# A change to a kernel

A Trainium2 kernel in raw Bass. Each change is traced through the code before it is run; then its result is given, and at the end why.

## The inputs

From the reference program:

~~~python
D_MODEL = 1024
BATCH = 1
SEQ = 256
DEPTH = 2
N_MEM = 256
EPS = 1e-6
A_WIDTH = D_MODEL // 2
A_CONV = 3
B_HEADS = 8
B_HEAD_DIM = D_MODEL // (2 * B_HEADS)
DILATED_PATTERN = ((128, 1), (512, 4), (2048, 16))
C_HEADS = 8
C_HEAD_DIM = D_MODEL // C_HEADS
C_CONV = 4
C_CHUNK = 64
X_HEADS = 4
X_HEAD_DIM = 64
D_FF = 2816
N_EXPERTS = 8
TOP_K = 2
D_FF_EXPERT = D_FF // 2
N_EVEN = (DEPTH + 1) // 2
N_ODD = DEPTH // 2
N_META = 16
BLOCK = 128
D_INNER = 2 * D_MODEL
SSD_HEAD_DIM = 64
SSD_HEADS = D_INNER // SSD_HEAD_DIM
SSD_GROUPS = 8
SSD_HEADS_PER_GROUP = SSD_HEADS // SSD_GROUPS
SSD_STATE = 128
CONV_WIDTH = 4
CONV_DIM = D_INNER + 2 * SSD_GROUPS * SSD_STATE
ATTN_HEAD_DIM = 64
ATTN_Q_HEADS = D_MODEL // ATTN_HEAD_DIM
ATTN_KV_HEADS = ATTN_Q_HEADS // 4
ATTN_REP = ATTN_Q_HEADS // ATTN_KV_HEADS
D_ATTN = ATTN_Q_HEADS * ATTN_HEAD_DIM
D_KV = ATTN_KV_HEADS * ATTN_HEAD_DIM
WINDOW = 128
ROPE_THETA = 10000.0
N_BRANCH = 2
D_FF_2 = 4 * D_MODEL
def setup_inputs(seed=0):
    out = dict(first_inputs(seed))
    for name, value in second_inputs(seed + 1).items():
        if name != "x":
            out[name + "_2"] = value
    return out
def setup_inputs(seed=0):
    import zlib
    import numpy as np
    out = dict(_drawn_inputs(seed))
    spreads = {}
    factors = {'norm_xattn': 8.0,
     'ev_k_norm': 2.894,
     'xa_q_norm': 2.935,
     'norm1_g_2': 3.955,
     'b_gate_2': 8.0,
     'conv_b_2': 8.0,
     'd_skip_2': 64.0,
     'ssd_norm_g_2': 5.996,
     'q_norm_g_2': 8.0,
     'k_norm_g_2': 8.0,
     'sinks_2': 26.243,
     'norm2_g_2': 2.953}
    for name, (base, spread) in spreads.items():
        noise = np.random.default_rng([zlib.crc32(name.encode()), seed]).standard_normal(out[name].shape)
        drawn = base * np.exp(spread * noise) if base else spread * noise
        out[name] = jnp.asarray(drawn.astype(out[name].dtype))
    for name, factor in factors.items():
        out[name] = (out[name] * factor).astype(out[name].dtype)
    return out
~~~

## The kernel

This version passes the check below. Parts that the changes do not touch are left out, as marked.

~~~python
from contextlib import ExitStack
import numpy as np
import concourse.bass as bass
from concourse import mybir
F32 = mybir.dt.float32
F32R = mybir.dt.float32r
U32 = mybir.dt.uint32
ALU = mybir.AluOpType
ACT = mybir.ActivationFunctionType
AX_X = mybir.AxisListType.X
P = 128
D = 1024
# ... lines 13 to 157 left out
    for seg, after in zip(order, order[1:] + [None]):
        seg.after = after
# ... lines 160 to 175 left out
    a.after, b.after = b, seg.after
# ... lines 177 to 192 left out
    at, out = 0, {}
# ... lines 194 to 199 left out
        self.sem, self.base = sem, 0
    def at(self, n):
        return self.base + n
# ... lines 203 to 206 left out
        self.sem, self.count = sem, 0
# ... lines 208 to 244 left out
        first = nc.lookup_mloc(self.router).addr + 4 * KD * N_EXPERTS
# ... lines 246 to 269 left out
        self.ps = ctx.enter_context(nc.psum_tensor("ps", [P, 8, 512], F32))
# ... lines 271 to 276 left out
    def par(self, name, first=0, n=1):
        at = self.par_at[name][0] + first
# ... lines 279 to 281 left out
    def con(self, name, first=0, n=None, rows=P):
        at, size = self.con_at[name]
# ... lines 284 to 329 left out
def rest_slot(p, dve, seg, j, i):
# ... lines 331 to 333 left out
    high, low = (half[seg.buf[j]][:, 0:cols] for half in p.split_of(seg))
    dve.tensor_tensor(low, p.ring[:, s, 0:cols], high.bitcast(F32),
# ... lines 336 to 345 left out
def gemm(p, name, xs, T, act_unit=None, dve_unit=None, signals=(), pair=lambda j: j % 2, before=None,
         act_late=None, dve_late=None, beside=None, first=0, lead=None, lead_parts=None):
# ... lines 348 to 422 left out
def keep_clock(p, pe, n, bank=6):
# ... lines 424 to 449 left out
def norm(p, src, gain, gain0, T):
    pairs = [slice(k, k + 2) for k in range(0, KD, 2)]
    n = len(pairs)
    x_high, x_low = p.halves(T)
    sums, means, roots, normed, high, low = (p.counted(s) for s in ("sums_ready", "means_ready", "roots_ready", "normed", "high_ready", "low_ready"))
# ... lines 455 to 465 left out
    def _(dve):
# ... lines 467 to 474 left out
        for c, ks in enumerate(pairs):
            dve.wait_ge(high.sem, high.at(c + 1))
            dve.tensor_tensor(x_low[:, ks], p.u[:, ks, 0:T], x_high[:, ks].bitcast(F32), ALU.subtract).then_inc(low.sem, 1)
    for s, m in ((sums, 1), (means, 1), (roots, 1), (normed, n), (high, n), (low, n)):
        s.close(m)
    return [(x_high, x_low)]
def unit_lead(p, pe, seg, bank, x, T, middle):
# ... lines 482 to 484 left out
    high, low = p.counted("high_ready"), p.counted("low_ready")
    pe.wait_ge(p.unit_free, seg.unit_base - 1)
    pe.wait_ge(p.rounded, seg.slot_base + s + 1)
    for part in range(KD // 2):
# ... lines 489 to 497 left out
    for part in range(KD // 2):
        pe.wait_ge(low.sem, low.at(part + 1 - KD // 2))
# ... lines 500 to 509 left out
    for part in range(KD // 2):
# ... lines 511 to 540 left out
def opening(p, x_tok, mem_tok, meta_tok, mem_x, memory, work):
    T = SEQ
# ... lines 543 to 571 left out
    def _(act):
# ... lines 573 to 585 left out
        for c in range(4):
            ks = slice(2 * c, 2 * c + 2)
# ... lines 588 to 590 left out
    def _(dve):
# ... lines 592 to 605 left out
        for c in range(4):
            ks = slice(2 * c, 2 * c + 2)
# ... lines 608 to 612 left out
    q, k, v, v_mem, v_tok, gains, q_scale, fill, conv, cat, at = work
    opening_products(p, mem_x, memory, q, k, v, v_mem, v_tok, at)
    opening_attention(p, q, k, v_mem, v_tok, gains, q_scale, fill, conv, cat, mem_x[0], at)
def opening_products(p, mem_x, memory, q, k, v, v_mem, v_tok, at):
    T = SEQ
    seg = p.plan["open"][0]
    N = len(seg.units)
    mem_sq, at = p.area(at, KD, T)
    mem_n, at = p.area(at, 2, 2, T)
    sq = p.work[:, 0:8 * T].rearrange("p (b k t) -> p b k t", b=4, k=2)
    rstd = p.rstd[:, 0:T]
    squares, sums, means, roots, normed, high, low = (p.counted(s) for s in (
# ... lines 625 to 628 left out
    def _(pe):
# ... lines 630 to 640 left out
        for j in range(N):
            act_in = p.halves(T) if j < 6 else mem_x[j // 2 - 3]
            if j in (6, 8):
                pe.wait_ge(low.sem, low.at(2 * j - 8))
            unit_high(p, pe, seg, j, 2 * (j % 2), act_in, T, cs=(0,))
# ... lines 646 to 668 left out
            unit_high(p, pe, seg, j, 2 * (j % 2), act_in, T, cs=(1,))
            unit_low(p, pe, seg, j, 2 * (j % 2), act_in, T)
    @p.block.scalar
    def _(act):
# ... lines 673 to 682 left out
        def high_part(i):
            ks = slice(2 * (i % 4), 2 * (i % 4) + 2)
            act.wait_ge(normed.sem, normed.at(i + 1))
            act.activation(mem_x[i // 4][0][:, ks], mem_n[:, i % 2], ACT.Copy).then_inc(high.sem, 1)
        for j in range(N):
            round_slot(p, act, *next_slot(seg, j, 0))
            if j == 0:
                for c in range(4):
                    ks = slice(2 * c, 2 * c + 2)
# ... lines 692 to 704 left out
    def _(dve):
# ... lines 706 to 710 left out
        def low_part(i):
            ks = slice(2 * (i % 4), 2 * (i % 4) + 2)
            dve.wait_ge(high.sem, high.at(i + 1))
            dve.tensor_tensor(mem_x[i // 4][1][:, ks], mem_n[:, i % 2], mem_x[i // 4][0][:, ks].bitcast(F32), ALU.subtract).then_inc(low.sem, 1)
        for j in range(N):
# ... lines 716 to 722 left out
            if 1 <= j <= 4:
                for i in (2 * j - 2, 2 * j - 1):
                    if i >= 2:
                        dve.wait_ge(low.sem, low.at(i - 1))
# ... lines 727 to 729 left out
    for c, n in ((squares, 4), (sums, 1), (means, 1), (roots, 1), (normed, 8), (high, 8), (low, 8)):
# ... lines 731 to 736 left out
def opening_attention(p, q, k, v_mem, v_tok, gains, q_scale, fill, conv, cat, split, at):
    T = SEQ
    seg, opened, after = p.plan["fill"][0], p.plan["open"][0], p.plan["ev_out"][0]
    probs, at = p.area(at, 4, T)
    turned_p, at = p.area(at, 3, 2, P)
    small, at = p.area(at, 4, 8)
    masked, at = p.area(at, 3, T)
    rows, at = p.area(at, T)
    rows = rows[0:16]
    picks, at = p.area(at, 16 * 64)
# ... lines 747 to 759 left out
    def item(i):
        h, t = i // 2, i % 2
        lo = 64 * (h % 2)
        return h, t, lo, slice(t * P, (t + 1) * P)
# ... lines 764 to 772 left out
    def _(pe):
        x = p.halves(T)
        def quarter(j, part):
            c = (part // 2,)
            if part % 2 == 0:
                unit_high(p, pe, seg, j, j % 2, x, T, cs=c, apart=False)
            else:
                unit_low(p, pe, seg, j, j % 2, x, T, cs=c, apart=False)
# ... lines 781 to 810 left out
        for part in range(4):
# ... lines 812 to 818 left out
        for part in range(2):
# ... lines 820 to 822 left out
        for i in range(N + 4):
# ... lines 824 to 833 left out
            if N <= i < N + 2:
# ... lines 835 to 838 left out
                unit_high(p, pe, after, 0, SCORE, split, T, part=slice(0, 6), cs=(i - N,))
# ... lines 840 to 843 left out
        unit_high(p, pe, after, 0, SCORE, split, T, part=slice(6, 8))
        unit_low(p, pe, after, 0, SCORE, split, T)
        for j in range(1, 4):
            unit_high(p, pe, after, j, 0 if j % 2 else SCORE, split, T)
            unit_low(p, pe, after, j, 0 if j % 2 else SCORE, split, T)
# ... lines 849 to 905 left out
    def _(dve):
        mark, sem = p.dve_steps.mark, p.dve_steps.sem
# ... lines 908 to 932 left out
        def cat_low_part(u):
            v = slice(2 * u, 2 * u + 2)
# ... lines 935 to 1012 left out
    T = src.shape[-1]
# ... lines 1014 to 1019 left out
def residual_low(p, dve, j, gain, g0, src=None):
    src = p.h1 if src is None else src
    T = src.shape[-1]
    high, low = p.counted("residual_high"), p.counted("residual_low")
# ... lines 1024 to 1027 left out
    ins.then_inc(low.sem, 1)
# ... lines 1029 to 1031 left out
def cross_attention(p, layer, late=None):
    T, X = SEQ, X_HEADS
    q_seg, o_seg = p.plan[f"xa_q{layer}"][0], p.plan[f"xa_o{layer}"][0]
    at = p.a0 + 12032
    q, at = p.area(at, 2, T)
    q_sq, at = p.area(at, 2, T)
    probs, at = p.area(at, X, 2, T)
    turned_p, at = p.area(at, X, 2, T)
    out, at = p.split_area(at, 2, T)
    small, at = p.area(at, 5, X, 2)
    q_scale, at = p.area(at, 2, X)
    spare, at = p.area(at, 4)
    peak, bias, den, inv = (small[:, i] for i in range(4))
    keys, values = p.mem_k[:, 2 * layer:2 * layer + 2], p.mem_v[:, 2 * layer:2 * layer + 2]
    low, squares = p.counted("residual_low"), p.counted("residual_squares")
# ... lines 1047 to 1053 left out
    def _(pe):
# ... lines 1055 to 1061 left out
        for part in range(3):
            pe.wait_ge(low.sem, low.at(part - 3))
            unit_high(p, pe, q_seg, 0, Q, x, T, part=slice(2 * part, 2 * part + 2))
            if part:
                row_squares(part - 1)
        unit_low(p, pe, q_seg, 0, Q, x, T, part=slice(0, 6))
        row_squares(2)
        pe.wait_ge(low.sem, low.at(0))
        unit_high(p, pe, q_seg, 0, Q, x, T, part=slice(6, 8))
        unit_low(p, pe, q_seg, 0, Q, x, T, part=slice(6, 8))
# ... lines 1072 to 1128 left out
        bank = p.ps[:, Q:Q + 2, 0:T]
# ... lines 1130 to 1219 left out
def residual_parts(p, pe, part):
    low = p.counted("residual_low")
    pe.wait_ge(low.sem, low.at(part - 3))
def gated_hidden(p, gate, silu, prod, unit_base, chunk):
    r = p.rstd[:, 0:SEQ]
    scaled, gated, product, high, low = (p.counted(s) for s in ("gate_scaled", "gate_ready", "product_ready", "high_ready", "low_ready"))
# ... lines 1226 to 1237 left out
    def dve_late(dve, u, j):
        dve.wait_ge(high.sem, u + high.at(1))
        dve.tensor_tensor(chunk(1, u, j), prod[:, j % 2], chunk(0, u, j).bitcast(F32), ALU.subtract).then_inc(low.sem, 1)
    return act_unit, dve_unit, act_late, dve_late
def hidden_low(p, chunks, per):
    low = p.counted("low_ready")
    def before(pe, i, j, n):
        if i == 0 and j == 0 and n % per == 0:
            pe.wait_ge(low.sem, low.at((n - chunks) // per + 1))
    return before
def dense_ffn(p):
    T, kt = SEQ, D_FF // P
    hidden, at = p.split_area(p.a0, kt, T)
    silu, at = p.area(at, 2, T)
    prod, at = p.area(at, 2, T)
    gate, at = p.area(at, 2, T)
    first = p.plan["ff_gu"][0]
# ... lines 1255 to 1265 left out
    padded, at = p.area(at, 4, T + 3)
    acc, at = p.area(at, 4, T)
# ... lines 1268 to 1296 left out
def layer_odd(p):
    T, H, M, n = SEQ, C_HEADS, 2 * C_HEADS, DELTA_CHUNK
# ... lines 1299 to 1301 left out
    raw, at = p.area(p.a0, 24, T)
    gB, at = p.area(at, H, 2, n)
    DT, at = p.area(at, M, n)
    NT, at = p.area(at, M, n)
    attn, at = p.area(at, M, n)
# ... lines 1307 to 1330 left out
    S, _ = p.area(at_s, H, n)
# ... lines 1332 to 1338 left out
    y_split = [p.arena_r[:, o:o + 8 * T].rearrange("p (k t) -> p k t", t=T) for o in (p.a0 + 24 * T + 3 * M * n, at + 2 * H * n)]
    decays = gB[:, :, 1]
    seg, after = p.plan["od_in"][0], p.plan["od_out"][0]
# ... lines 1342 to 1357 left out
    z_raw, z_in, w_raw, w_in, s_raw, s_in, o_raw, o_sq_ok, og_ok = (p.counted(s) for s in (
        "values_ready", "values_taken", "key_weights_ready", "key_weights_taken", "state_ready", "state_taken", "outputs_ready",
        "output_squares_ready", "outputs_gated"))
    sums, means, roots, inverse, spread, y_ok, high, low = (p.counted(s) for s in (
        "sums_ready", "means_ready", "roots_ready", "inverse_ready", "spread_ready", "heads_scaled", "high_ready", "low_ready"))
    block = lambda b: slice(64 * b, 64 * b + 64)
    group = lambda g: slice(G * g, G * g + G)
    half = lambda a: slice(8 * a, 8 * a + 8)
# ... lines 1366 to 1368 left out
    strip = lambda i: slice(32 * i, 32 * i + 32)
    sums_at = lambda c: p.ps[:, (6, 3)[c], (2 + c) * n:(3 + c) * n]
    OUT = (6, 4, 0, 6)
# ... lines 1372 to 1396 left out
    def _(pe):
# ... lines 1398 to 1454 left out
        for j in range(1, U):
            unit_high(p, pe, seg, j, 2 * (j % 2), x, T, cs=(0,))
            beside(j)
            unit_high(p, pe, seg, j, 2 * (j % 2), x, T, cs=(1,))
            unit_low(p, pe, seg, j, 2 * (j % 2), x, T)
        def pairs(a):
            for m in range(8 * a, 8 * a + 8):
                for b in range(2):
                    yield m, block(b), slice(64 * b, 64 * b + 64)
# ... lines 1464 to 1480 left out
                mm = pe.matmul(bank8(4 + a)[r, m % 8], X[r, m], Um[r, m] if l else eye(r), start=True, stop=True)
            mm.then_inc(xu_ok.sem, 1)
        def turn(i):
            if i == 0:
                pe.wait_ge(conved.sem, conved.at(CONV))
                pe.wait_ge(attn_ok.sem, attn_ok.at(4))
            if i >= 2:
                pe.wait_ge(taken.sem, taken.at(i - 1))
            src = vT if i < 4 else kT
            for m in range(G * (i % 4), G * (i % 4) + G):
                mm = pe.transpose(bank4(6 + i % 2)[:, m % G], src[:, m], p.con("ident"))
            mm.then_inc(turned.sem, 1)
        for l in range(L):
            for a in range(2):
                level_x(l, a)
            for a in range(2):
                level_update(l, a)
                if 1 <= l <= 4:
                    turn(2 * (l - 1) + a)
        for a in range(2):
            pe.wait_ge(t_ok.sem, t_ok.at(2 * L - 1 + a))
            for m in range(8 * a, 8 * a + 8):
                mm = pe.matmul(bank8(a)[64:P, m % 8], NT[0:64, m, 64:P], Tm[0:64, m], start=True, stop=True)
            mm.then_inc(y_raw.sem, 1)
        for a in range(2):
            pe.wait_ge(y_in.sem, y_in.at(a + 1))
            pe.wait_ge(u_ok.sem, u_ok.at(2 * L - 1 + a))
            for m in range(8 * a, 8 * a + 8):
                mm = pe.matmul(bank8(2 + a)[0:64, m % 8], Y[64:P, m], full[64:P, m, 64:P], start=True, stop=True)
            mm.then_inc(corner.sem, 1)
        def heads(a):
            return [(h, h % 4, 2 * h) for h in range(4 * a, 4 * a + 4)]
        pe.wait_ge(taken.sem, taken.at(8))
        pe.wait_ge(zero_ok.sem, zero_ok.at(1))
        for a in range(2):
            pe.wait_ge(full_ok.sem, full_ok.at(a + 1))
            for h, i, m in heads(a):
                mm = pe.matmul(bank4(a)[:, i], full[:, m], v_tok[:, m], start=True, stop=True)
            mm.then_inc(z_raw.sem, 1)
            for h, i, m in heads(a):
                mm = pe.matmul(bank4(4 + a)[:, i], kb[:, h], full[:, m + 1], start=True, stop=True)
            mm.then_inc(w_raw.sem, 1)
        for a in range(2):
            pe.wait_ge(z_in.sem, z_in.at(a + 1))
            for h, i, m in heads(a):
                mm = pe.matmul(bank4(6 + a)[:, i], kd[:, h], z0[:, h], start=True, stop=True)
            mm.then_inc(s_raw.sem, 1)
        for a in range(2):
            for h, i, m in heads(a):
                mm = pe.matmul(bank4(2 + a)[:, i], z0[:, h], attn[:, m], start=True, stop=True)
            mm.then_inc(o_raw.sem, 1)
        def row_sums(c):
            pe.wait_ge(o_sq_ok.sem, o_sq_ok.at(2 * c + 2))
            for h, i, r in strips:
                mm = pe.matmul(sums_at(c)[strip(i)], p.con("whole_col", 15 - r, 32), o_sq[c][:, h], start=(r == 0), stop=(r == 1))
            mm.then_inc(sums.sem, 1)
        def spread_rows(c):
            pe.wait_ge(inverse.sem, inverse.at(c + 1))
            for h, i, r in strips:
                pick = p.con("ident", first=32 * i + r, n=1)[strip(i)].to_broadcast([32, P])
                mm = pe.matmul(bank4(i)[:, 2 * c + r], pick, rows[strip(i), c * n:(c + 1) * n], start=True, stop=True)
                if r and i % 2:
                    mm.then_inc(spread.sem, 1)
        for a in range(2):
            pe.wait_ge(w_in.sem, w_in.at(a + 1))
            pe.wait_ge(s_in.sem, s_in.at(a + 1))
            for h, i, m in heads(a):
                pe.matmul(bank4(a)[:, i], full[:, m + 1], v_tok[:, m + 1], start=True, stop=False)
                mm = pe.matmul(bank4(a)[:, i], w[:, h], S[:, h], start=False, stop=True)
            mm.then_inc(z_raw.sem, 1)
            if a == 0:
                row_sums(0)
        pe.wait_ge(qd_ok.sem, qd_ok.at(1))
        for a in range(2):
            pe.wait_ge(z_in.sem, z_in.at(3 + a))
            for h, i, m in heads(a):
                pe.matmul(bank4(4 + a)[:, i], S[:, h], decays[:, h], start=True, stop=False)
                mm = pe.matmul(bank4(4 + a)[:, i], z1[:, h], attn[:, m + 1], start=False, stop=True)
            mm.then_inc(o_raw.sem, 1)
            if a == 0:
# ... lines 1561 to 1584 stand in the diff
        def convolve(j):
            bank = p.ps[:, 2 * (j % 2):2 * (j % 2) + 2, 0:T]
            b = 2 * (j % 2)
            act.activation(padded[:, b:b + 2, 3:3 + T], bank, ACT.Copy)
            for c in range(2):
                ins = act.activation(acc[:, b + c], bank[:, c], ACT.Copy, scale=p.par("od_conv", 3 * 24 + weight_chunk(j) + c))
            ins.then_inc(p.unit_free, 1)
        def silu(j):
            b = 2 * (j % 2)
            act.wait_ge(step.sem, step.at(6 * j + 6))
            act.activation(raw[:, 2 * j:2 * j + 2], acc[:, b:b + 2], ACT.Silu).then_inc(conved.sem, 1)
        def square(j):
            if j >= 4:
                act.wait_ge(ssk_ok.sem, ssk_ok.at(1))
            act.wait_ge(conved.sem, conved.at(j + 1))
            act.activation(sq[:, j % 4], raw[:, 2 * j:2 * j + 2], ACT.Square).then_inc(squared.sem, 1)
        for j in range(U):
            round_slot(p, act, *next_slot(seg, j, 0))
            if j == 0:
                act.wait_ge(small_in.sem, small_in.at(1))
                act.activation(beta, pair[:, 0], ACT.Sigmoid)
                act.activation(na, p.par("od_a_log", 0, H), ACT.Exp)
                act.wait_ge(args.sem, args.at(1))
                act.activation(temps[:, 1], temps[:, 1], ACT.Exp).then_inc(tables.sem, 1)
            if j == 1:
                act.wait_ge(args.sem, args.at(2))
                act.activation(temps[:, 3], temps[:, 2], ACT.Ln).then_inc(tables.sem, 1)
            if 1 <= j <= CONV:
                silu(j - 1)
            if 2 <= j <= 9:
                square(j - 2)
            if j == 7:
                act.wait_ge(gc_turned.sem, gc_turned.at(1))
                act.activation(gc_rows, p.ps[0:M, 6, 0:n], ACT.Copy).then_inc(rows_ok.sem, 1)
            if j == CONV:
                for g in range(4):
                    act.wait_ge(dt_ok.sem, dt_ok.at(g + 1))
                    act.activation(DT[:, group(g)], DT[:, group(g)], ACT.Exp).then_inc(exp_ok.sem, 1)
            if j == CONV + 1:
                act.wait_ge(arg_ok.sem, arg_ok.at(1))
                act.activation(kdc, kdc, ACT.Exp)
                act.activation(eg, gc, ACT.Exp).then_inc(col_ok.sem, 1)
                act.activation(decays, decays, ACT.Exp).then_inc(R_ok.sem, 1)
            if j == CONV + 2:
                act.activation(rho, ske, ACT.Sqrt).then_inc(rho_ok.sem, 1)
            act.wait_ge(p.part_done, seg.part_base + j + 1)
            if j < CONV:
                convolve(j)
            else:
                bank = p.ps[:, 2 * (j % 2):2 * (j % 2) + 2, 0:T]
                act.activation(gates[:, 2 * (j - CONV):2 * (j - CONV) + 2], bank, ACT.Copy).then_inc(p.unit_free, 1)
        act.wait_ge(p.unit_free, seg.unit_base + U)
        round_slot(p, act, *next_slot(after, 0, 0))
        for g in range(4):
            act.activation(gates[:, 2 * g:2 * g + 2], gates[:, 2 * g:2 * g + 2], ACT.Silu)
        act.wait_ge(rho_ok.sem, rho_ok.at(1))
        act.wait_ge(col_ok.sem, col_ok.at(2))
        for i in range(8):
            act.wait_ge(turned.sem, turned.at(i + 1))
            for m in range(G * (i % 4), G * (i % 4) + G):
                src = bank4(6 + i % 2)[:, m % G]
                if i < 4:
                    ins = act.activation(v_tok[:, m], src, ACT.Copy, scale=flat(rho)[:, m:m + 1])
                elif m % 2:
                    ins = act.activation(kb[:, m // 2], src, ACT.Copy, scale=flat(eg)[:, m:m + 1])
                else:
                    ins = act.activation(kd[:, m // 2], src, ACT.Copy, scale=flat(kdc)[:, m:m + 1])
            ins.then_inc(taken.sem, 1)
        for a in range(2):
            act.wait_ge(y_raw.sem, y_raw.at(a + 1))
            act.activation(Y[64:P, half(a)], bank8(a)[64:P], ACT.Copy).then_inc(y_in.sem, 1)
        for a in range(2):
            act.wait_ge(corner.sem, corner.at(a + 1))
            act.activation(full[0:64, half(a), 64:P], bank8(2 + a)[0:64], ACT.Copy, scale=-1.0).then_inc(full_ok.sem, 1)
        for a in range(2):
            act.wait_ge(w_raw.sem, w_raw.at(a + 1))
            act.activation(w[:, 4 * a:4 * a + 4], bank4(4 + a), ACT.Copy, scale=-1.0).then_inc(w_in.sem, 1)
        def output_squares(c, a):
            act.wait_ge(o_raw.sem, o_raw.at(2 * c + a + 1))
            act.activation(o_sq[c][:, 4 * a:4 * a + 4], bank4((4 if c else 2) + a), ACT.Square).then_inc(o_sq_ok.sem, 1)
# ... lines 1665 to 1667 left out
        def output_high(c, a):
            hs = slice(4 * a, 4 * a + 4)
            act.wait_ge(y_ok.sem, y_ok.at(2 * c + a + 1))
            act.activation(y_split[0][:, hs, c * n:(c + 1) * n], y[:, hs, c], ACT.Copy).then_inc(high.sem, 1)
# ... lines 1672 to 1686 left out
    def _(dve):
        link, mark, sem = p.dve_steps.link, p.dve_steps.mark, p.dve_steps.sem
# ... lines 1689 to 1791 left out
        def gate(c, a):
            hs = slice(4 * a, 4 * a + 4)
            dve.wait_ge(o_sq_ok.sem, o_sq_ok.at(2 * c + a + 1))
            dve.scalar_tensor_tensor(og[:, hs, c], bank4((4 if c else 2) + a), p.par("od_o_norm"), gates[:, hs, c * n:(c + 1) * n],
                                     ALU.mult, ALU.mult).then_inc(og_ok.sem, 1)
# ... lines 1797 to 1804 left out
        def scale(c, a):
            hs = slice(4 * a, 4 * a + 4)
            dve.wait_ge(spread.sem, spread.at(2 * c + a + 1))
            dve.wait_ge(og_ok.sem, og_ok.at(2 * c + a + 1))
            by_strip = lambda v: v[:, hs, c].rearrange("p (r i) t -> p r i t", i=2)
            scales = p.ps[:, 2 * a:2 * a + 2, 2 * c * n:2 * (c + 1) * n].rearrange("p i (r t) -> p r i t", t=n)
            dve.tensor_tensor(by_strip(y), by_strip(og), scales, ALU.mult).then_inc(y_ok.sem, 1)
        def output_low(c, a):
            hs = slice(4 * a, 4 * a + 4)
            dve.wait_ge(high.sem, high.at(2 * c + a + 1))
            dve.tensor_tensor(y_split[1][:, hs, c * n:(c + 1) * n], y[:, hs, c], y_split[0][:, hs, c * n:(c + 1) * n].bitcast(F32), ALU.subtract).then_inc(low.sem, 1)
# ... lines 1816 to 1838 left out
        for j in range(4):
            dve.wait_ge(p.part_done, after.part_base + j + 1)
            o = p.h1[:, 2 * j:2 * j + 2, 0:T]
            b = OUT[j]
# ... lines 1843 to 1846 left out
    for c, m in ((small_ok, 1), (small_in, 1), (args, 2), (tables, 2), (g_ok, 1), (gc_ok, 1), (gc_in, 1), (gc_turned, 1), (rows_ok, 1),
# ... lines 1848 to 1851 left out
                 (z_raw, 4), (z_in, 4), (w_raw, 2), (w_in, 2), (s_raw, 2), (s_in, 2), (o_raw, 4), (o_sq_ok, 4), (og_ok, 4), (sums, 2),
                 (means, 2), (roots, 2), (inverse, 2), (spread, 4), (y_ok, 4), (high, 4), (low, 4)):
# ... lines 1854 to 1885 left out
    h_tok, at = p.split_area(third, 2, D)
    xg, at = p.split_area(at, KD, SEQ)
    hidden, at = p.split_area(at, D_FFE // P, P)
# ... lines 1889 to 1899 left out
        half, t, c0, bank = TOKEN_GROUPS[g]
        act.wait_ge(turned.sem, turned.at(g + 1))
        act.activation(h_tok[half][:, t, c0 * P:(c0 + 4) * P], p.ps[:, bank, :], ACT.Copy).then_inc(moved.sem, 1)
def moe(p):
    T, E, N = SEQ, N_EXPERTS, EXPERT_TILES
    seg, before = p.plan["moe"][0], p.plan["xa_o1"][0]
# ... lines 1906 to 1909 left out
    hid, at = p.area(0, 3, 256)
    silu, at = p.area(at, 2, 256)
    ohT = p.arena_r[:, at:at + 2 * T].rearrange("p (e t) -> p e t", t=T)
    assert at + 2 * T <= 2048
    x, at = p.area(2048, 2, E)
    top, at = p.area(at, 2, E)
    idx, at = p.area(at, 2, 2)
    chosen, at = p.area(at, 4, E)
    mask, at = p.area(at, 2, E)
    place, at = p.area(at, 2, N)
    rw, at = p.area(at, 2, 1 + N)
    rws, at = p.area(at, 4, 1 + N)
    gap, at = p.area(at, 2, 1)
    w, at = p.area(at, 2, 2)
    shares, at = p.area(at, 4, E)
    over, at = p.area(at, 3, E)
    sel, at = p.area(at, OVERFLOW, E)
    prod, at = p.area(at, 2 * OVERFLOW, E)
    ids, at = p.area(at, OVERFLOW)
    spare, at = p.area(at, 4)
# ... lines 1930 to 1936 left out
    gated, turned, high, low = (p.counted(s) for s in ("gate_ready", "hidden_turned", "high_ready", "low_ready"))
    back_raw, back_ok, y_ok, scattered, added = (p.counted(s) for s in (
# ... lines 1939 to 1958 left out
    def _(pe):
# ... lines 1960 to 2035 left out
        def scatter(q, s, bank):
# ... lines 2037 to 2042 left out
            for c in (0, 1):
                cs = slice((2 * s + c) * P, (2 * s + c + 1) * P)
                for e in range(len(tiles)):
                    for half in range(2):
                        mm = pe.matmul(p.ps[:, bank, c * T:(c + 1) * T], y[half][:, e, cs], ohT[:, e],
                                       start=(e == 0 and half == 0), stop=(e == len(tiles) - 1 and half == 1))
            mm.then_inc(scattered.sem, 1)
        def turn_hidden(t, u):
            evicted(t, u)
            if 6 * t + u >= 2:
                pe.wait_ge(low.sem, low.at(6 * t + u - 1))
# ... lines 2054 to 2073 left out
        def down(t, j):
# ... lines 2075 to 2077 left out
            pe.wait_ge(low.sem, low.at(6 * t + s + 1))
# ... lines 2079 to 2139 left out
        pe.wait_ge(y_ok.sem, y_ok.at(N))
# ... lines 2141 to 2156 left out
    def _(act):
# ... lines 2158 to 2169 left out
        def output_high(t):
            finished(t, 16)
            act.activation(y[0][:, t % 2].rearrange("p (b d) -> p b d", b=2), p.ps[:, 2:4, :], ACT.Copy, scale=rows_of(t)[:, 1 + t:2 + t]).then_inc(y_ok.sem, 1)
# ... lines 2173 to 2223 left out
    def _(dve):
# ... lines 2225 to 2229 left out
        def hidden_low(t, u):
            c = width(u) // P
            dve.wait_ge(high.sem, high.at(6 * t + u + 1))
            cs = slice(2 * u, 2 * u + c)
            dve.tensor_tensor(hidden[1][:, cs], p.ps[:, 6 + u % 2, 0:c * P].rearrange("p (c t) -> p c t", t=P), hidden[0][:, cs].bitcast(F32),
                              ALU.subtract).then_inc(low.sem, 1)
        def output_low(t):
            dve.wait_ge(y_ok.sem, y_ok.at(t + 1))
# ... lines 2238 to 2346 left out
    for c, m in ((logits, 1), (masked, 1), (counted, 2), (totals_in, 1), (tokens, 8), (moved, 8), (sums, 1), (means, 1), (roots, 1), (gaps, 1),
                 (exps, 1), (weighed, 2), (placed, PAIRS), (gathered, 8 * PAIRS), (x_high, 4 * PAIRS), (x_low, 4 * PAIRS), (rows_raw, PAIRS),
                 (rows_ok, PAIRS), (gated, 6 * N), (turned, 6 * N), (high, 6 * N), (low, 6 * N), (back_raw, PAIRS), (back_ok, PAIRS),
                 (y_ok, N), (scattered, 4 * PAIRS), (added, 4 * PAIRS), (router_ok, 1), (raw_sq, 4)):
# ... lines 2351 to 2360 left out
def layer_two(p, l):
    T = L2
    skip = N_META if l == 1 else 0
    S = T - skip
    xs, at = p.area(p.a0, 32, T)
    rows, at = p.area(at, 2, T)
# ... lines 2367 to 2370 left out
    H = SSD_HEADS
# ... lines 2372 to 2392 left out
    earlier, last = split_segment(rest, 1)
    earlier.unit0, last.unit0 = rest.unit0, rest.unit0 + len(rest.units)
    middle.after = earlier
    p.plan[f"xbc{l}"] = [first_round, middle, earlier, last]
    LAST_UNIT = last.unit0 + len(last.units) - 1
# ... lines 2398 to 2402 left out
    M, W, A_META, COLS = N_META, SSD_R * SSD_P, 5, 6
    meta_area, _ = p.area(at_q + 2216, 2 * W + P + SSD_R * M)
    xdt0, at = p.area(at_q + 2216, W)
    xdec0, at = p.area(at, W)
    b_tok0, at = p.area(at, P)
    mt0, at = p.area(at, SSD_R, M)
# ... lines 2409 to 2421 left out
    def take_meta(dve, g, j):
# ... lines 2423 to 2425 left out
        hs = slice(4 * g, 4 * g + 4)
# ... lines 2427 to 2470 left out
    q, at = p.area(p.a0 + 48 * T, 8, T)
    kv, at = p.area(at, 4, T)
    gates, at = p.area(at, 16, S)
    y_split, _ = p.split_area(p.a0 + 16 * T, 16, S)
# ... lines 2475 to 2477 left out
    mix(p, l, x[0], xs, rows, q, kv, gates, y_split, v_tok, k_turned, q_scale, skip, at_q, at, (cols, e0, ddec0, tri, meta_area, xdt0, xdec0, b_tok0, mt0, turn_meta, meta_copies, take_meta))
    attention_down(p, l, q, kv, k_turned, v_tok, q_scale, skip, y_split, gates, S, p.a0)
# ... lines 2480 to 2482 left out
def unit_out(p, bank, c, T, apart, at=0):
    return p.ps[:, bank + c, at:at + T] if apart else p.ps[:, bank, c * T:(c + 1) * T]
def unit_high(p, pe, seg, j, bank, x, T, first=0, part=slice(None), cs=(0, 1), apart=True, at=0):
    unit = seg.units[j]
    (s,) = seg.first_used[j]
    b = seg.buf[s]
    if part.start in (None, 0):
        number = seg.unit_base + j + 1
        if number > 2:
            pe.wait_ge(p.unit_free, number - 2)
        pe.wait_ge(p.rounded, seg.slot_base + s + 1)
    for c in cs[0:len(unit)]:
        for slot, k, col, xk, which in unit[c][part]:
            for i in range(2):
                pe.matmul(unit_out(p, bank, c, T, apart, at), p.wh[b][:, col:col + P], x[i][:, xk, first:first + T], start=(k == 0 and i == 0), stop=False)
def unit_low(p, pe, seg, j, bank, x, T, first=0, part=slice(None), cs=(0, 1), apart=True, at=0, last=True):
    unit = seg.units[j]
    (s,) = seg.first_used[j]
    b = seg.buf[s]
    if part.start in (None, 0):
        pe.wait_ge(p.split, seg.slot_base + s + 1)
    for c in cs[0:len(unit)]:
        chunk = unit[c]
        for slot, k, col, xk, which in chunk[part]:
            mm = pe.matmul(unit_out(p, bank, c, T, apart, at), p.wl[b][:, col:col + P], x[0][:, xk, first:first + T], start=False, stop=(k == len(chunk) - 1))
    if part.stop in (None, len(chunk)) and c == len(unit) - 1 and last:
        mm.then_inc(p.part_done, 1)
def mix(p, l, x, xs, rows, q, kv, gates, y_split, v_tok, k_turned, q_scale, skip, at, spare, early):
    T, S = L2, L2 - skip
    H, R, G, W = SSD_HEADS, SSD_R, SSD_GROUPS, SSD_R * SSD_P
    seg = p.plan[f"mix{l}"][0]
    N, M = len(seg.units), N_META
    LAST = 2 * G + 1
    dt, acum = rows[0:H, 0], rows[0:H, 1]
    s0, at = p.area(at, W)
    s1, at = p.area(at, W)
    xdt, at = p.area(at, 2, W)
    xdec, at = p.area(at, W)
    b_tok, at = p.area(at, P)
    cbm, at = p.area(at, P)
    gl, at = p.area(at, 2, R)
    ztmp, at = p.area(at, 2, S)
# ... lines 2525 to 2629 left out
    def _(pe):
# ... lines 2631 to 2672 left out
        def spreads(g):
            for i in range(g, g + 4):
                if g:
                    pe.wait_ge(scaled.sem, scaled.at(i - 3))
                strip = slice(32 * (i % 4), 32 * (i % 4) + 32)
# ... lines 2678 to 2686 left out
        for j in range(N):
# ... lines 2688 to 2718 left out
            unit_high(p, pe, seg, j, 2 * (j % 2), x, width, first, cs=(0,))
# ... lines 2720 to 2727 left out
            unit_high(p, pe, seg, j, 2 * (j % 2), x, width, first, cs=(1,))
            unit_low(p, pe, seg, j, 2 * (j % 2), x, width, first)
    @p.block.scalar
    def _(act):
# ... lines 2732 to 2784 left out
        def high_part(g):
            act.wait_ge(scaled.sem, scaled.at(g + 1))
            act.activation(y_split[0][:, 2 * g:2 * g + 2], y[:, 2 * g:2 * g + 2], ACT.Copy).then_inc(high.sem, 1)
# ... lines 2788 to 2821 left out
    def _(dve):
        mark, sem = p.dve_steps.mark, p.dve_steps.sem
        heads = lambda v: v.rearrange("p (r d) -> p r d", d=SSD_P)
        wide = lambda v, rows: v[:, :, None].to_broadcast([rows, R, SSD_P])
        def take(g, c, j):
            hs = slice(4 * g, 4 * g + 4)
# ... lines 2828 to 2866 left out
        def low_part(g):
            cs = slice(2 * g, 2 * g + 2)
            dve.wait_ge(high.sem, high.at(g + 1))
            dve.tensor_tensor(y_split[1][:, cs], y[:, cs], y_split[0][:, cs].bitcast(F32), ALU.subtract).then_inc(lowered.sem, 1)
# ... lines 2871 to 2933 left out
def attention_down(p, l, q, kv, k_turned, v_tok, q_scale, skip, x, gates, S, at):
    HEADS = 2
    steps = [(hp, i) for hp in range(ATTN_HEADS // HEADS) for i, (first, _) in enumerate(CHUNKS2) if first >= skip]
    probs, at = p.area(at, 4, HEADS * (L2 + 1))
    probs = probs.rearrange("p b (h k) -> p b h k", h=HEADS)
    turned_p, at = p.area(at, 2, HEADS * 3 * P)
    turned_p = turned_p.rearrange("p b (h n t) -> p b h n t", h=HEADS, n=3)
    small, at = p.area(at, 4, 4, HEADS)
# ... lines 2942 to 2948 left out
    after = p.plan[f"attn_down{l}"][0]
# ... lines 2950 to 2953 left out
        first, nq = CHUNKS2[steps[k][1]]
# ... lines 2955 to 2972 left out
    def _(pe):
        def do_scores(k):
# ... lines 2975 to 2980 left out
            for h in range(HEADS):
                rows = slice(64 * h, 64 * h + 64)
# ... lines 2983 to 2995 left out
        def do_heads(k):
# ... lines 2997 to 3002 left out
            last = len(tiles(k)) - 1
            for n, (o, rows) in enumerate(tiles(k)):
                rows = rows_of(k, rows)
                for h in range(HEADS):
                    mm = pe.matmul(p.ps[64 * h:64 * h + 64, HEAD + k % 2, 0:nq], v_tok[0:rows, n, 64 * g:64 * g + 64], turned_p[0:rows, k % 2, h, n, 0:nq],
                                   start=(n == 0), stop=(n == last))
            mm.then_inc(head_ok.sem, 1)
        def do_quarter(n):
# ... lines 3011 to 3013 left out
            ks = slice(0, half) if part % 2 == 0 else slice(half, 2 * half)
            (unit_high if part < 2 else unit_low)(p, pe, seg, j, j % 2, x, S, 0, ks)
        pe.wait_ge(scaled.sem, scaled.base)
        do_scores(0)
        for k in range(N + 3):
# ... lines 3019 to 3029 left out
            if N <= k < N + 2:
                if k == N:
                    pe.wait_ge(taken.sem, taken.at(N))
                unit_high(p, pe, after, 0, SCORE, p.halves(S), S, part=slice(0, 6), cs=(k - N,))
    @p.block.vector
    def _(dve):
        mark, sem = p.dve_steps.mark, p.dve_steps.sem
# ... lines 3037 to 3120 left out
def project(p, l, gates, rot, split, S, skip):
    down, out = p.plan[f"attn_down{l}"][0], p.plan[f"w_o{l}"][0]
    merged, product, high, low, moved = (p.counted(s) for s in ("merged_ready", "gated_product_ready", "high_ready", "low_ready", "heads_moved"))
    N = 4
    h = p.h[:, :, skip:L2]
    bank = lambda j: 0 if j % 2 else 6
    @p.block.tensor
    def _(pe):
        x = p.halves(S)
        pe.wait_ge(moved.sem, moved.base)
        unit_high(p, pe, down, 0, bank(0), x, S, part=slice(6, 8))
        unit_low(p, pe, down, 0, bank(0), x, S)
        for j in range(1, N):
            unit_high(p, pe, down, j, bank(j), x, S)
            unit_low(p, pe, down, j, bank(j), x, S)
        pe.wait_ge(low.sem, low.at(N - 1))
        unit_high(p, pe, out, 0, bank(0), split, S, part=slice(0, 6))
        pe.wait_ge(low.sem, low.at(N))
        unit_high(p, pe, out, 0, bank(0), split, S, part=slice(6, 8))
        unit_low(p, pe, out, 0, bank(0), split, S)
        for j in range(1, N):
            unit_high(p, pe, out, j, bank(j), split, S)
            unit_low(p, pe, out, j, bank(j), split, S)
# ... lines 3144 to 3155 left out
    def _(dve):
        for j in range(N):
            cs = slice(2 * j, 2 * j + 2)
# ... lines 3159 to 3162 left out
            dve.tensor_tensor(gates[:, cs], gates[:, cs], rot, ALU.add).then_inc(merged.sem, 1)
            dve.wait_ge(high.sem, high.at(j + 1))
            dve.tensor_tensor(split[1][:, cs], gates[:, cs], split[0][:, cs].bitcast(F32), ALU.subtract).then_inc(low.sem, 1)
# ... lines 3166 to 3184 left out
    for c in (merged, high, low):
        c.close(N)
    residual_close(p)
def mlp_two(p, l):
    skip = N_META if l == 1 else 0
    T = L2 - skip
    h = p.h[:, :, skip:L2]
    hidden, at = p.split_area(p.a0, FF2 // P, T)
    relu, at = p.area(at, 2, T)
    square, at = p.area(at, 4, T)
    back, at = p.area(at, 2, T)
    seg, down = p.plan[f"up{l}"][0], p.plan[f"down{l}"][0]
    squared, high, low = p.counted("squares_ready"), p.counted("high_ready"), p.counted("low_ready")
# ... lines 3198 to 3212 left out
    def dve_unit(dve, i, u, j, bank):
# ... lines 3214 to 3217 left out
        dve.tensor_tensor(at_dyn(hidden[1], 2 * u, 2), square[:, b:b + 2], at_dyn(hidden[0], 2 * u, 2).bitcast(F32), ALU.subtract).then_inc(low.sem, 1)
# ... lines 3219 to 3244 left out
        p.mem_k, at = p.area(0, 4, SEQ)
        p.mem_v, at = p.area(at, 4, SEQ)
        p.a0 = at
        memory, at = p.area(at, KD, SEQ)
        conv, _ = p.area(p.a0, 4, SEQ + A_CONV - 1)
        mem_x0, at = p.split_area(at, KD, SEQ)
        mem_x1, _ = p.split_area(at, KD, SEQ)
        fill, at = p.area(at, 2 * KD // 2, SEQ)
        cat, _ = p.area(at, 4, SEQ)
        at += KD * SEQ
        q, at = p.area(at, 4, SEQ)
        k, at = p.area(at, 4, SEQ)
        v, at = p.area(at, 4, SEQ)
        v_tok, at = p.area(at, 2, 512)
# ... lines 3259 to 3266 left out
        first = p.order[0]
# ... lines 3268 to 3326 left out
    at = 0
# ... lines 3328 to 3384 left out
        first = {"kv": 7200, "z": 0, "q": 6176, "gate": 7712}
# ... lines 3386 to 3441 left out
    for n, (first, rows) in enumerate(CHUNKS2):
# ... lines 3443 to 3476 left out
~~~

## The check

Each version is built for the chip and then run in the instruction-level simulator with its race detector on. The run must end, and the outputs must be finite and agree with the reference within bounds. A version can fail by a data race, a semaphore race, a deadlock, NaN or inf, wrong values, a read of memory that it has not written, or a refusal by the build. The simulator fills memory that was never written with NaN and refuses most reads of bytes that still belong to an earlier tile.

## Change 1, to the kernel above

~~~diff
--- before.py
+++ after.py
@@ -1561,24 +1561,18 @@
                 pe.wait_ge(z_in.sem, z_in.at(4))
                 pe.wait_ge(og_ok.sem, og_ok.at(2))
                 spread_rows(0)
-        def out_high(j, c, cs=(0, 1)):
-            for part in range(2):
-                if j == 0:
-                    pe.wait_ge(low.sem, low.at(2 * c + part + 1))
-                unit_high(p, pe, after, j, OUT[j], y_split, n, first=c * n, part=slice(4 * part, 4 * part + 4), cs=cs, at=c * n)
-        out_high(0, 0, cs=(0,))
+        pe.wait_ge(y_ok.sem, y_ok.at(2))
         row_sums(1)
-        out_high(0, 0, cs=(1,))
-        unit_low(p, pe, after, 0, OUT[0], y_split, n, last=False)
         spread_rows(1)
-        pe.wait_ge(og_ok.sem, og_ok.at(4))
-        out_high(1, 0)
-        unit_low(p, pe, after, 1, OUT[1], y_split, n, last=False)
-        for j in range(2):
-            out_high(j, 1)
-            unit_low(p, pe, after, j, OUT[j], y_split, n, first=n, at=n)
-        for j in range(2, 4):
-            unit_high(p, pe, after, j, OUT[j], y_split, T)
+        for j in range(4):
+            if j == 0:
+                for part in range(2):
+                    pe.wait_ge(low.sem, low.at(part + 3))
+                    unit_high(p, pe, after, 0, OUT[j], y_split, T, part=slice(4 * part, 4 * part + 4))
+            else:
+                if j == 1:
+                    pe.wait_ge(og_ok.sem, og_ok.at(4))
+                unit_high(p, pe, after, j, OUT[j], y_split, T)
             unit_low(p, pe, after, j, OUT[j], y_split, T)
     @p.block.scalar
     def _(act):
~~~

### Trace

1. The diff has one region, in the tensor block of `layer_odd`.
 - Hunk a: `out_high` goes. It issued `unit_high` on chunk `c` (width `n`, columns `c*n`) with waits on `low`.
 - Hunk b: the first `out_high(0, 0, cs=(0,))` (bank 6) before `row_sums(1)` becomes `pe.wait_ge(y_ok.sem, y_ok.at(2))`.
 - Hunk c: the bank 7 half of unit 0 and `unit_low(..., last=False)` between `row_sums(1)` and `spread_rows(1)` go. The latter two now run back to back.
 - Hunk d: the column-split issue of units 0 and 1 becomes full width `T`. Unit 0 is in two parts behind `low.at(3)` and `low.at(4)`, and unit 1 behind `og_ok.at(4)`. Units 2 and 3 stay at full width.

2. Banks. `OUT = (6, 4, 0, 6)` and `unit_out` with `apart=True` give `bank + c`: unit 0 uses banks 6,7; unit 1 uses 4,5; unit 2 uses 0,1; unit 3 uses 6,7. `sums_at(0)` is bank 6, columns 2n:3n; `sums_at(1)` is bank 3, columns 3n:4n. `spread_rows(c)` writes banks 0..3, slots 2c and 2c+1. With two chunks in T = 256, n is 128, so a unit fills columns 0:256 of its bank.

3. Hunk b: can `row_sums(1)` write bank 3 while VectorE reads it? `scale(0, a)` reads `p.ps[:, 2 * a:2 * a + 2, 0:2n]`, so `scale(0, 1)` reads banks 2 and 3. The Trainium skill's PSUM page says two engines on one bank and quadrant collide even at disjoint columns. The old order reached `row_sums(1)` after `low.at(2)`, which followed `scale(0, 1)` through `high`. The new wait is `y_ok.at(2)`, and `y_ok` is incremented by the `scale` instruction itself: `scale(0,0)` gives 1 and `scale(0,1)` gives 2. ScalarE waits at `2 * c + a + 1`, which fixes that count order. Both reads are complete, so bank 3 is free.

4. Other readers of bank 3: `gate(0, 1)` and `output_squares(0, 1)` read bank 2+1 = 3. `scale(0, 1)` waits for `og_ok.at(2)`, and `gate` waits for `o_sq_ok`, so `y_ok.at(2)` covers both. `row_sums(1)` also waits for `o_sq_ok.at(4)`, which covers its operand `o_sq[1]`.

5. Hunk c: `spread_rows(1)` writes banks 0..3 after `inverse.at(2)`. Banks 0..3 were last read by `scale(0, *)` (closed by `y_ok.at(2)`), by the eviction of `z_raw` (closed by `z_in.at(4)` before `spread_rows(0)`), and by the reader of `sums_at(1)` in bank 3. The instruction that reads those sums is in left-out lines, but it feeds the chain sums, means, roots, inverse, and the wait on `inverse.at(2)` is at its end. The first pair increments `spread` to 3 after bank 1; `scale(1, 0)` then reads banks 0,1 while PE writes 2,3. That overlap is on different banks.

6. Did the removed `low.at(2)` protect anything else? Only PE work moved. `row_sums(1)` reads `o_sq[1]`, and `spread_rows(1)` reads `rows` columns n:2n. Before, both ran after the `y_split` writes for chunk 0 had landed, so those writes did not destroy these operands. Chunk 1 of `y_split` is written only after `spread.at(3)`. Spread matmul operands for strips 2,3 are read while `scale(1, 0)` may run, exactly the old overlap. Matmuls complete in program order by the TensorE page, so the increments still stand for the earlier matmuls.

7. Hunk d, unit 0, part 0. Trip `part=0`: wait `low.at(3)`, then `unit_high(..., T, part=slice(0, 4))` reads `x[i][:, xk, 0:256]` for its first four entries. `output_low(c, a)` waits for `high.at(2c+a+1)` and covers `hs = 4a:4a+4`, so counts 1,2,3,4 are (0,0),(0,1),(1,0),(1,1). At 3, heads 0..3 of both chunks are complete in `y_split[1]`, and `y_split[0]` preceded them through `high`. Do the four entries use only heads 0..3? The old code paired `part` with `low.at(2 * c + part + 1)` over the same slice, and that needed this mapping: for c = 1 it waited for 3 and then 4. Trip `part=1`: `low.at(4)`, heads 4..7. Complete.

8. Accumulation. `start=(k == 0 and i == 0)` fires once per bank for unit 0: bank 6 and bank 7, in part 0. The loop is c outside the entries, and part 1 has k from 4 up, so there is no second clear. `unit_low` follows with `start=False` and ends with `stop=(k == len(chunk) - 1)`. Only one group is open per bank. The output is 256 fp32 columns, inside a bank. The old form needed two starts per bank; the new one needs one.

9. Is bank 6 or 7 free for unit 0? The `s_raw` results sat there, and PE waited for `s_in.at(2)`. `sums_at(0)` was read before `inverse.at(1)`, waited for in `spread_rows(0)`. `turned` evictions were covered by `taken.at(8)`. Nothing printed after that reads 6,7 until VectorE's `part_done` wait.

10. Units 1, 2, 3. Unit 1, banks 4,5: `gate(1, a)` and `output_squares(1, a)` read `bank4(4 + a)`; `og_ok.at(4)` comes before `unit_high` for j = 1. Unit 2, banks 0,1: the last reader is `scale(1, 0)`, before `low.at(3)`; already waited for. Unit 3, banks 6,7: `unit_high` waits for `unit_free` at `unit_base + 4 - 2`, so units 0 and 1 have been taken, as in the old code.

11. Counts. `part_done` needs one increment per unit. `unit_low` has `last=True` by default, `part.stop` None and `c == len(unit) - 1`, so there are four, in the order 0,1,2,3. Old units 0 and 1 suppressed the chunk 0 call and counted once too. `spread` stays 4 and `sums` 2, which match the `close` values.

12. Deadlock? Each PE increment is compared for what must come before it. `sums` 2: now needs `y_ok` 2 and `o_sq_ok` 4; it needed `low` 2, hence `y_ok` 2, plus slot 0 rounded. `spread` 3,4: now lack the `split` wait of slot 0. `part_done` 1: needs rounded and split slot 0 and `low` 4, but no longer slot 1. Each later unit needs nothing the old one did not. `y_ok` 2 depends on `spread` 1,2 and `og_ok` 2, from work before the wait. `low` 3,4 depend on `spread` 3,4, issued before unit 0. All prerequisites are subsets, so whatever sits in the left-out engine lines cannot form a new cycle.

13. Weight buffers. Reuse is signalled by `part_done` through slot logic that is left out, but each increment still follows the last read of its own unit. Unit 1's reads of slot 1 now all precede `part_done` 2, as before. `unit_high` repeats `rounded` and `unit_low` repeats `split` for each unit.

14. Semaphore use. `y_ok` gains PE as a second waiter; VectorE alone increments it, in order, and the `close` list has `(y_ok, 4)`, so `at(2)` uses the right base. Does any name vanish? `out_high` has no remaining printed user; `row_sums` and `spread_rows` stay defined above.

15. Values: the same products over the same k and the same three high/low terms are summed per column. Only the column grouping changed, and units 2 and 3 already used width T with `y_split`.

16. Weighing. No step left a fault. The riskiest new access is `row_sums(1)` into bank 3 close behind `scale(0, 1)`, and `pe.wait_ge(y_ok.sem, y_ok.at(2))` closes it. The forecast is that the version gives up overlap but passes.

Verdict before the run: it passes the check (chance of passing: 95 in 100).

### Result

The version passed the check.

## Why change 1 passed

A near version failed with a data race:

~~~text
PsumBankConflict: PSUM bank conflict (core 0): PE WRITE(ps) and the earlier DVE READ(ps) both use PSUM bank 3, partitions 0-31, and nothing orders them: the earlier instruction is DVE instruction #559 and engine PE is only synchronized with DVE instructions through #558.
Prior Instruction I-8763 : DVE TensorTensor wait:S[outputs_gated]>=2 out=[dt.float32@u_set+1024:[[2176, 128], [256, 4], [1, 128]]] in=[dt.float32@arena_set+11264:[[22400, 128], [256, 4], [1, 128]], dt.float32@ps_set+1024:[[4096, 128], [128, 2], [512, 2], [1, 128]]] op=AluOpType.mult  update:S[heads_scaled]++1
[cut]
~~~

From that version to this one:

~~~diff
--- before.py
+++ after.py
@@ -1562,4 +1562,5 @@
                 pe.wait_ge(og_ok.sem, og_ok.at(2))
                 spread_rows(0)
+        pe.wait_ge(y_ok.sem, y_ok.at(2))
         row_sums(1)
         spread_rows(1)
~~~

The exposed point is `row_sums(1)`. It writes `sums_at(1)`, columns 3n:4n of bank 3, while `scale(0, 1)` reads columns 0:2n of banks 2 and 3. The columns are disjoint, but the Trainium skill's PSUM page counts a collision by bank and quadrant.

The old code ran `out_high(0, 0, cs=(0,))` first. Its `low.at(2)` followed `scale(0, 1)` through `high` and `y_ok`. The change removes that wait. `pe.wait_ge(y_ok.sem, y_ok.at(2))` replaces it, because `scale` itself increments `y_ok` on completion.

The near version lacks only that line, and its message names the pair's reader. DVE TensorTensor I-8763 waits for `outputs_gated` at 2, updates `heads_scaled`, and reads `ps_set+1024` as two banks of 512 with two rows of 128, which is banks 2 and 3 in `scale(0, 1)`. The PE write to bank 3, partitions 0-31, fits the first strip of `row_sums(1)`; this is likely, since the message gives the PE write no id. PE was synchronized with DVE only through #558 and the reader is #559. The `o_sq_ok.at(4)` wait that remains follows ScalarE squares and does not cover this read.

On a chip. No chip run of this version is shown, and a pass in the simulator leaves that open.

The trace in hindsight. The forecast was right. Step 3 decided it: it named bank 3, the reader `scale(0, 1)`, the lost `low.at(2)` and the new `y_ok.at(2)`; the near version's message confirms this. Step 5 relied on left-out lines for the order of `strips` and for the reader of `sums_at(1)`. Step 8 took the k numbering of the unit entries from outside the printed code, and step 2 took n = 128, which the message's row length of 128 supports. The passing run settles, for the simulator, the doubts over full-width accumulation in step 8, the freed banks in steps 9 and 10, and deadlock in step 12.

To carry over. When matmul work moves away from between a VectorE read of a PSUM bank and a later TensorE write to that bank, find which removed wait ordered the two, and require a wait that still implies the read has completed, even when the columns are disjoint.
